# Forgetting-attention layer with RMS norms, gated output and gated embedding add

A Trainium2 kernel in raw Bass, and a series of changes to it. Each change is traced through the code, then its result is given.

The kernel loads x, scales it by the pre-norm weight and splits it into high and low float32r halves `xh` and `xl`, so that each projection is three matmuls per 128-row slice. After the V and forget-gate stage, eight steps, one per head pair, walk a list from `step_order`: the tensor engine computes logits, transposes ("turn") and weighs probabilities, and fills in the next pair's Q and K blocks, while the scalar and vector engines evacuate, exponentiate and split. PSUM banks 0–3 hold logits, 4–5 turned chunks, 6 the weighted sum and 7 the Q/K block. A `TAIL` list finishes the last pair, and the z, output, norm and gate stages reuse the banks and `lp`. Every cross-engine order is a semaphore increment on a finished instruction and a `wait_ge` on a running count.

## The inputs

The reference program's inputs, by name, type and shape:

~~~text
x: float32 [1, 1024, 1024]
p: float32 [1, 1, 1024, 256]
ln_pre: float32 [1, 1024]
ln_post: float32 [1, 1024]
fox_w_in: float32 [1, 1024, 4112]
fox_b_f: float32 [1, 16]
fox_w_out: float32 [1, 1024, 1024]
s5_w_in: float32 [0, 1024, 2048]
s5_lambda_re: float32 [0, 64, 64]
s5_lambda_im: float32 [0, 64, 64]
s5_log_dt: float32 [0, 64]
s5_b_re: float32 [0, 64, 64, 16]
s5_b_im: float32 [0, 64, 64, 16]
s5_c_re: float32 [0, 64, 16, 64]
s5_c_im: float32 [0, 64, 16, 64]
s5_d: float32 [0, 1024]
s5_w_glu: float32 [0, 1024, 1024]
s5_b_glu: float32 [0, 1024]
s5_w_out: float32 [0, 1024, 1024]
ple_w_proj: float32 [1, 256, 1024]
ple_w_gate: float32 [1, 1024, 1024]
ple_b_gate: float32 [1, 1024]
~~~

## The kernel

This version passes the check below.

~~~python
from contextlib import ExitStack
import numpy as np
import concourse.bass as bass
from concourse import mybir
from concourse.alu_op_type import AluOpType as ALU
F32 = mybir.dt.float32
F32R = mybir.dt.float32r
BF16 = mybir.dt.bfloat16
ACT = mybir.ActivationFunctionType
P = 128
D = 1024
T = 1024
KT = D // P
TT = T // P
HEADS = 16
HD = 64
PAIRS = HEADS // 2
QUADS = HEADS // 4
VC = 4 * HD + 4
PLE = 256
PK = PLE // P
EPS = 1e-6
NEG = -1e30
BIG = 3e38
HALF = 512
GW = 256
GROUPS = T // GW
UNITS = 2 * GROUPS
SCALE = HD ** -0.5
MMS = 3
W_HALF = (0, 1, 0)
M_HALF = (0, 0, 1)
BLOCK = KT * MMS
QK_BLOCKS = 4
U_Z = 2 * PAIRS
U_Y = U_Z + KT
U_G = U_Y + KT
U_END = U_G + KT
CHUNKS = [(g, r, c) for g in range(GROUPS) for r in range(2) for c in range(g + 1)]
NCH = len(CHUNKS)
LAG = CHUNKS.index((GROUPS - 1, 0, 0))
def chunks_until(g, r):
    return CHUNKS.index((g, r, g)) + 1
def step_order(first=False, last=False):
    def chunks_of(j):
        g = GROUPS - 1 if j < 2 else (j - 2) // 2
        back = int(j < 2)
        return [] if first and back else [(back, n) for n, (a, r, _) in enumerate(CHUNKS) if (a, r) == (g, j % 2)]
    chain = [x for j in range(TT) for x in chunks_of(j)] + [(0, LAG)]
    order, at, filled = [], 0, 0
    for j in range(TT):
        mine = chunks_of(j)
        order.append(("logits", j))
        if not mine:
            order.append(("exp", j))
        goal = (j + 1) * QK_BLOCKS * BLOCK // TT
        for q in range(max(1, len(mine))):
            if mine:
                if first and at == 0:
                    order.append(("turn", *chain[0]))
                if j % 2 and q == len(mine) - 1:
                    order.append(("scale", j))
                order.append(("turn", *chain[at + 1]))
                if q == 0:
                    order.append(("exp", j))
                    if j % 2 and q == len(mine) - 1:
                        order.remove(("exp", j))
                        order.insert(order.index(("scale", j)), ("exp", j))
            until = goal if q >= len(mine) - 1 else filled + (goal - filled) // (len(mine) - q)
            while filled < until and not last:
                m1 = min(until, (filled // BLOCK + 1) * BLOCK)
                order.append(("fill", filled, m1))
                filled = m1
                if filled % BLOCK == 0:
                    order.append(("block", filled // BLOCK - 1))
            if mine:
                order.append(("weigh", *chain[at]))
                at += 1
        if ("scale", j) not in order:
            order.append(("scale", j))
    return order
TAIL = [x for n in range(LAG, NCH) for x in ([("turn", 0, n + 1)] if n + 1 < NCH else []) + [("weigh", 0, n)]]
def key_width(j):
    w = (j + 1) * P
    return w, (1 if w <= HALF else 2)
PLACES = 4
PLACE_W = [(TT - PLACES + 1 + s) * P for s in range(PLACES)]
PLACE_AT = [sum(PLACE_W[:s]) for s in range(PLACES)]
HEAD_W = sum(PLACE_W)
def build(nc, x_nat, x_t, wv, w_all, w_ple, p_t, f_bias, g_pre, g_post, b_gate, scratch, out_t):
    with ExitStack() as ctx:
        def sb(name, shape, dt):
            return ctx.enter_context(nc.sbuf_tensor(name, shape, dt))
        def sem(name):
            return ctx.enter_context(nc.semaphore(name))
        xh = sb("xh", [P, KT, T], F32R)
        xl = sb("xl", [P, KT, T], F32R)
        qk = sb("qk", [P, 2, 4, T], F32R)
        vs = sb("vs", [P, TT, 2, P], F32R)
        pt = sb("pt", [P, 2, 2, 2, GW], F32R)
        wraw = sb("wraw", [P, KT * P], F32)
        wsp = sb("wsp", [P, 2, 2, KT * P], F32R)
        vo = sb("vo", [P, PAIRS, T], F32)
        lp = sb("lp", [P, 2 * HEAD_W], F32)
        cb = sb("cb", [P, 2, T], F32)
        rstd_b = sb("rstd_b", [P, T], F32)
        ident = sb("ident", [P, P], F32)
        ident16 = sb("ident16", [P, P], BF16)
        mask16 = sb("mask16", [P, P], BF16)
        ones = sb("ones", [P, P], F32)
        zeros = sb("zeros", [P, P], F32)
        fl = sb("fl", [P, TT, HEADS], F32)
        vecs = sb("vecs", [P, 3, KT], F32)
        bf = sb("bf", [HEADS, 1], F32)
        col = sb("col", [P, 4, TT], F32)
        nmax = sb("nmax", [P, 2 * TT], F32)
        rsum = sb("rsum", [P, 2 * TT], F32)
        rinv = sb("rinv", [P, 2 * TT], F32)
        oc = sb("oc", [P, 2, GW], F32)
        ps = ctx.enter_context(nc.psum_tensor("ps", [P, 8, HALF], F32))
        SB, TB, OB, PB = 0, 4, 6, 7
        g_pre_sb, g_post_sb, b_gate_sb = (vecs[:, i, :] for i in range(3))
        wv_raw = [lp[:, i * KT * VC:(i + 1) * KT * VC].rearrange("p (k n) -> p k n", k=KT) for i in range(2)]
        x_nat_sb = [lp[:, 2 * KT * VC:2 * KT * VC + D], cb[:, 0, :]]
        square_out = cb[:, 1, :]
        wv_sp = qk[:].rearrange("p a b t -> p (a b t)")[:, 0:KT * 2 * VC].rearrange("p (k h n) -> p k h n", k=KT, h=2)
        diag = lp[:, 2 * HEAD_W - TT * P:].rearrange("p (t n) -> p t n", t=TT)
        gate_work = [lp[0:HEADS, i * T:(i + 1) * T] for i in range(4)]
        work = [lp[:, i * T:(i + 1) * T] for i in range(2)]
        x_res = [lp[:, (2 + i) * T:(3 + i) * T] for i in range(2)]
        ple_raw = [lp[:, 4 * T + i * PK * P:4 * T + (i + 1) * PK * P] for i in range(2)]
        ple_sp = vs[:].rearrange("p a b n -> p (a b n)")[:, 0:4 * PK * P].rearrange("p (i h n) -> p i h n", i=2, h=2)
        p_sp = qk[:, 0, :, :].rearrange("p (h k) t -> p h k t", h=2)
        sq_sum = cb[:, 0, :]
        def f32(ap):
            return ap.bitcast(F32)
        def banks(bank, n=2):
            return ps[:, bank:bank + n, :].rearrange("p b n -> p (b n)")
        def lp_at(r, j):
            at = r * HEAD_W + PLACE_AT[j % PLACES]
            return lp[:, at:at + (j + 1) * P]
        x_in = [sem(f"x_in{k}") for k in range(KT)]
        x_nat_in = [sem(f"x_nat_in{i}") for i in range(2)]
        wv_in = [sem(f"wv_in{i}") for i in range(2)]
        x_res_in = [sem(f"x_res_in{i}") for i in range(2)]
        ple_in = [sem(f"ple_in{i}") for i in range(2)]
        out_done = [sem(f"out_done{i}") for i in range(2)]
        p_in = [sem(f"p_in{i}") for i in range(PK)]
        (vecs_in, w_in, cb_in, gates_out) = map(sem, ("vecs_in", "w_in", "cb_in", "gates_out"))
        (zeros_set, const_set, x_hi, x_lo, wv_hi, wv_lo, wv_used, v_ready, v_used_act, v_used_dve) = map(sem, (
            "zeros_set", "const_set", "x_hi", "x_lo", "wv_hi", "wv_lo", "wv_used", "v_ready", "v_used_act", "v_used_dve"))
        (squares, col_act, col_dve, diag_set, rstd_spread, rstd_set, fl_turned, gate_act, gate_dve) = map(sem, (
            "squares", "col_act", "col_dve", "diag_set", "rstd_spread", "rstd_set", "fl_turned", "gate_act", "gate_dve"))
        (w_hi, w_lo, block_ready, block_scaled, block_hi, block_lo) = map(sem, (
            "w_hi", "w_lo", "block_ready", "block_scaled", "block_hi", "block_lo"))
        (logits_ready, logits_set, probs_set, sums_inverted, probs_scaled) = map(sem, (
            "logits_ready", "logits_set", "probs_set", "sums_inverted", "probs_scaled"))
        (turned, pt_hi, pt_lo, pv_done, o_copied, o_added, vs_hi, vs_lo) = map(sem, (
            "turned", "pt_hi", "pt_lo", "pv_done", "o_copied", "o_added", "vs_hi", "vs_lo"))
        (chunk_ready, z_scaled, z_sig, z_mul, oz_set, oz_hi, oz_lo, p_hi, p_lo) = map(sem, (
            "chunk_ready", "z_scaled", "z_sig", "z_mul", "oz_set", "oz_hi", "oz_lo", "p_hi", "p_lo"))
        (y_set, sq_set, sq_added, sum_ready, x1_scaled, x1_set, x1_hi, x1_lo) = map(sem, (
            "y_set", "sq_set", "sq_added", "sum_ready", "x1_scaled", "x1_set", "x1_hi", "x1_lo"))
        (ple_hi, ple_lo, ple_ready, g_sig, g_mul, g_add, sq_clear) = map(sem, (
            "ple_hi", "ple_lo", "ple_ready", "g_sig", "g_mul", "g_add", "sq_clear"))
        act_passed, dve_passed = sem("act_passed"), sem("dve_passed")
        block = ctx.enter_context(nc.Block())
        def later(c):
            return not (isinstance(c, int) and c < 2)
        def wait_apart(eng, passed):
            eng.sem_inc(passed, 1)
        @block.sync
        def _(sp):
            def load_w(u, first=False):
                if not first:
                    sp.wait_ge(w_lo, u)
                sp.dma_start(wraw[:], w_all[bass.ds(u, 1), :, :].rearrange("o p n -> p (o n)")).then_inc(w_in, 16)
            def load_gates(pr):
                for r in range(2):
                    sp.dma_start(cb[:, r, :], scratch[bass.ds(pr * 2 + r, 1), :].to_broadcast([P, T])).then_inc(cb_in, 16)
            for i, v in enumerate((g_pre, g_post, b_gate)):
                sp.dma_start(vecs[:, i, :], v).then_inc(vecs_in, 16)
            sp.dma_start(bf[:], f_bias).then_inc(vecs_in, 16)
            sp.dma_start(vo[:, 0, :], x_t[0, :, :]).then_inc(x_in[0], 16)
            sp.dma_start(wv_raw[0], wv[0, :, :, :]).then_inc(wv_in[0], 16)
            for k in range(1, KT):
                sp.dma_start(vo[:, k, :], x_t[k, :, :]).then_inc(x_in[k], 16)
            sp.dma_start(wv_raw[1], wv[1, :, :, :]).then_inc(wv_in[1], 16)
            load_w(0, first=True)
            for t in range(TT):
                if t >= 2:
                    sp.wait_ge(squares, t - 1)
                sp.dma_start(x_nat_sb[t % 2], x_nat[t, :, :]).then_inc(x_nat_in[t % 2], 16)
            for c in range(2, QUADS):
                sp.wait_ge(wv_lo, (c - 1) * KT // 2)
                sp.dma_start(wv_raw[c % 2], wv[c, :, :, :]).then_inc(wv_in[c % 2], 16)
            load_w(1)
            sp.wait_ge(gate_dve, 6)
            sp.dma_start(scratch, gate_work[0]).then_inc(gates_out, 16)
            sp.wait_ge(gates_out, 16)
            load_gates(0)
            load_w(2)
            load_w(3)
            with sp.Fori(0, PAIRS - 1) as pr:
                load_w(pr * 2 + 4)
                load_w(pr * 2 + 5)
                sp.wait_ge(logits_set, (pr + 1) * 2 * TT)
                load_gates(pr + 1)
            sp.wait_ge(logits_set, PAIRS * 2 * TT)
            for k in range(PK):
                sp.dma_start(cb[:, k, :], p_t[k, :, :]).then_inc(p_in[k], 16)
            with sp.Fori(U_Z + 2, U_G + 2) as u:
                load_w(u)
            sp.wait_ge(sq_added, KT)
            def load_ple(c, par):
                if later(c):
                    sp.wait_ge(ple_lo, c - 1)
                sp.dma_start(ple_raw[par], w_ple[bass.ds(c, 1), :, :].rearrange("o p n -> p (o n)")).then_inc(ple_in[par], 16)
            load_ple(0, 0)
            load_ple(1, 1)
            for c in range(KT):
                if c >= 2:
                    sp.wait_ge(x1_set, c - 1)
                sp.dma_start(x_res[c % 2], x_t[c, :, :]).then_inc(x_res_in[c % 2], 16)
            def store(c, par):
                sp.wait_ge(g_add, c + 1)
                sp.dma_start(out_t[bass.ds(c, 1), :, :].rearrange("o p n -> p (o n)"), work[par]).then_inc(out_done[par], 16)
            with sp.Fori(0, KT // 2 - 1) as i:
                for h in range(2):
                    load_w(i * 2 + U_G + 2 + h)
                    load_ple(i * 2 + 2 + h, h)
                    store(i * 2 + h, h)
            for c in (KT - 2, KT - 1):
                store(c, c % 2)
            for par in range(2):
                sp.wait_ge(out_done[par], KT // 2 * 16)
        @block.gpsimd
        def _(pool):
            nc.gpsimd.memset(zeros[:], 0.0).then_inc(zeros_set, 1)
            nc.gpsimd.memset(ones[:], 1.0).then_inc(const_set, 1)
            pool.wait_ge(zeros_set, 1)
            nc.gpsimd.affine_select(out=ident[:], in_=zeros[:], compare_op=ALU.not_equal, fill=1.0, base=0,
                                    pattern=[[-1, P]], channel_multiplier=1).then_inc(const_set, 1)
            nc.gpsimd.affine_select(out=mask16[:], in_=zeros[:], compare_op=ALU.is_ge, fill=NEG, base=0,
                                    pattern=[[-1, P]], channel_multiplier=1).then_inc(const_set, 1)
            pool.wait_ge(const_set, 2)
            nc.gpsimd.tensor_copy(ident16[:], ident[:]).then_inc(const_set, 1)
            with pool.Fori(0, PAIRS) as pr:
                for g in range(GROUPS):
                    for r in range(2):
                        head = slice(HD * r, HD * r + HD)
                        if g == 0 and r == 0:
                            pool.wait_ge(vs_lo, (pr + 1) * 2)
                        pool.wait_ge(o_copied, pr * UNITS + 2 * g + r + 1)
                        dst = vo[head, bass.ds(pr, 1), g * GW:(g + 1) * GW].rearrange("p o n -> p (o n)")
                        nc.gpsimd.tensor_tensor(dst, oc[head, 0, :], oc[head, 1, :], ALU.add).then_inc(o_added, 1)
            pool.wait_ge(o_added, PAIRS * UNITS)
            def gate_o(c, par):
                pool.wait_ge(z_mul, c + 1)
                o = vo[:, bass.ds(c, 1), :].rearrange("p o n -> p (o n)")
                nc.gpsimd.tensor_tensor(o, o, work[par], ALU.mult).then_inc(oz_set, 1)
            with pool.Fori(0, KT // 2) as i:
                for h in range(2):
                    gate_o(i * 2 + h, h)
            for c in range(KT):
                pool.wait_ge(x_res_in[c % 2], (c // 2 + 1) * 16)
                pool.wait_ge(x1_scaled, c + 1)
                nc.gpsimd.tensor_tensor(vo[:, c, :], vo[:, c, :], x_res[c % 2], ALU.add).then_inc(x1_set, 1)
        @block.tensor
        def _(pe):
            mm = nc.tensor.matmul
            pe.wait_ge(const_set, 4)
            def v_chunk(c):
                for k in range(KT):
                    pe.wait_ge(x_lo, k + 1)
                    if k % 2 == 0:
                        pe.wait_ge(wv_lo, c * (KT // 2) + k // 2 + 1)
                    for t in range(TT):
                        if k == 0 and not isinstance(c, int):
                            pe.wait_ge((v_used_act, v_used_dve)[t % 2], (c - 1) * (TT // 2) + t // 2 + 1)
                        for n in range(MMS):
                            m = mm(ps[:, t, 0:VC], (xh, xl)[M_HALF[n]][:, k, t * P:(t + 1) * P], wv_sp[:, k, W_HALF[n], :],
                                   start=(k == 0 and n == 0), stop=(k == KT - 1 and n == MMS - 1))
                        if k == KT - 1:
                            m.then_inc(v_ready, 1)
                    if k % 2 and k < KT - 1:
                        m.then_inc(wv_used, 1)
            v_chunk(0)
            with pe.Fori(1, QUADS) as c:
                v_chunk(c)
            for used in (v_used_act, v_used_dve):
                pe.wait_ge(used, QUADS * TT // 2)
            def spread_rstd():
                for n in range(2):
                    m = mm(ps[:, 2 + n, :], ones[:], diag[:, 4 * n:4 * n + 4, :].rearrange("p t n -> p (t n)"),
                           start=True, stop=True)
                m.then_inc(rstd_spread, 1)
            for t in range(TT):
                m = nc.tensor.transpose(ps[0:HEADS, t // 4, (t % 4) * P:(t % 4 + 1) * P], fl[:, t, :], ident[:])
            m.then_inc(fl_turned, 1)
            pe.wait_ge(diag_set, 1)
            spread_rstd()
            def project(par, n, m0, m1, bank):
                for m in range(m0, m1):
                    k, e = divmod(m, MMS)
                    last = mm(ps[:, bank, :], wsp[:, par, W_HALF[e], k * P:(k + 1) * P],
                              (xh, xl)[M_HALF[e]][:, k, n * HALF:(n + 1) * HALF], start=(m == 0), stop=(m == BLOCK - 1))
                return last
            def qk_part(pr, f0, f1):
                b, m0 = divmod(f0, BLOCK)
                if m0 == 0:
                    if b % 2 == 0:
                        pe.wait_ge(w_lo, pr * 2 + b // 2 + 1)
                    if not (isinstance(pr, int) and pr == 0 and b == 0):
                        pe.wait_ge(block_lo, pr * QK_BLOCKS + b)
                last = project(b // 2, b % 2, m0, m0 + f1 - f0, PB)
                if m0 + f1 - f0 == BLOCK:
                    last.then_inc(block_ready, 1)
            for b in range(QK_BLOCKS):
                qk_part(0, b * BLOCK, (b + 1) * BLOCK)
            def logits(pr, par, j, first):
                w, nb = key_width(j)
                part = w // nb
                cols = max(part, 2 * P)
                if j == 0:
                    pe.wait_ge(block_lo, (pr + 1) * QK_BLOCKS)
                if not first:
                    pe.wait_ge(logits_set, pr * 2 * TT + 2 * j)
                for e in range(MMS):
                    for b in range(nb):
                        for r in range(2):
                            head = slice(HD * r, HD * r + HD)
                            mm(ps[:, SB + 2 * r + b, 0:cols], qk[head, par, W_HALF[e], j * P:(j + 1) * P],
                               qk[head, par, 2 + M_HALF[e], b * part:b * part + cols],
                               start=(e == 0), stop=(e == MMS - 1 and b < nb - 1), skip_group_check=True)
                for r in range(2):
                    mm(ps[:, SB + 2 * r + nb - 1, part - P:part], ident16[:], mask16[:], start=False, stop=True,
                       skip_group_check=True).then_inc(logits_ready, 1)
            def turn(pr, n):
                g, r, c = CHUNKS[n]
                if c == 0:
                    pe.wait_ge(probs_scaled, pr * 2 * TT + (2 * g + 1) * 2 + r + 1)
                if not isinstance(pr, int) or pr * NCH + n >= 2:
                    pe.wait_ge(pt_lo, pr * NCH + n - 1)
                for i in range(2):
                    for q in range(2):
                        key, query = 2 * c + i, 2 * g + q
                        src = zeros[:] if key > query else lp_at(r, query)[:, key * P:(key + 1) * P]
                        m = nc.tensor.transpose(ps[:, TB + n % 2, i * GW + q * P:i * GW + (q + 1) * P], src, ident[:])
                m.then_inc(turned, 1)
            def weigh(pr, n):
                g, r, c = CHUNKS[n]
                if c == 0:
                    if g == 0 and r == 0:
                        pe.wait_ge(vs_lo, pr * 2 + 1)
                    if not (isinstance(pr, int) and pr == 0 and g == 0 and r == 0):
                        pe.wait_ge(o_copied, pr * UNITS + 2 * g + r)
                if g == 1 and r == 0 and c == 1:
                    pe.wait_ge(vs_lo, pr * 2 + 2)
                pe.wait_ge(pt_lo, pr * NCH + n + 1)
                for i in range(2):
                    for h in range(2):
                        m = mm(ps[:, OB, 0:GW], vs[:, 2 * c + i, r, :], pt[:, n % 2, h, i, :],
                               start=(c == 0 and i == 0 and h == 0), stop=(c == g and i == 1 and h == 1))
                m.then_inc(pv_done, 1)
            def step(pr, par, first=False, last=False):
                for what, *a in step_order(first, last):
                    if what == "logits":
                        logits(pr, par, a[0], first and a[0] == 0)
                    elif what == "turn":
                        turn(pr - a[0], a[1])
                    elif what == "fill":
                        qk_part(pr + 1, a[0], a[1])
                    elif what == "weigh":
                        weigh(pr - a[0], a[1])
            step(0, 0, first=True)
            with pe.Fori(0, (PAIRS - 2) // 2) as i:
                step(i * 2 + 1, 1)
                step(i * 2 + 2, 0)
            step(PAIRS - 1, (PAIRS - 1) % 2, last=True)
            for what, _, n in TAIL:
                (turn if what == "turn" else weigh)(PAIRS - 1, n)
            def whole(u, par, split=None):
                pe.wait_ge(w_lo, u + 1)
                for n in range(2):
                    for k in range(KT):
                        if split is not None and n == 0:
                            pe.wait_ge(split, k + 1)
                        last = project(par, n, k * MMS, (k + 1) * MMS, 2 * par + n)
                last.then_inc(chunk_ready, 1)
            pe.wait_ge(logits_set, PAIRS * 2 * TT)
            whole(U_Z, 0)
            whole(U_Z + 1, 1)
            with pe.Fori(1, KT // 2) as i:
                for h in range(2):
                    pe.wait_ge(z_mul, i * 2 + h - 1)
                    whole(i * 2 + h + U_Z, h)
            pe.wait_ge(z_mul, KT)
            whole(U_Y, 0, split=oz_lo)
            whole(U_Y + 1, 1)
            with pe.Fori(1, KT // 2) as i:
                for h in range(2):
                    pe.wait_ge(y_set, i * 2 + h - 1)
                    whole(i * 2 + h + U_Y, h)
            pe.wait_ge(sq_added, KT)
            for t in range(TT):
                m = mm(ps[:, 6, t:t + 1], sq_sum[:, t * P:(t + 1) * P], ones[:, 0:1], start=True, stop=True)
            m.then_inc(sum_ready, 1)
            def embed(c, par):
                pe.wait_ge(ple_lo, c + 1)
                for n in range(2):
                    for m in range(PK * MMS):
                        k, e = divmod(m, MMS)
                        last = mm(ps[:, 4 + 2 * par + n, :], ple_sp[:, par, W_HALF[e], k * P:(k + 1) * P],
                                  p_sp[:, M_HALF[e], k, n * HALF:(n + 1) * HALF],
                                  start=(m == 0), stop=(m == PK * MMS - 1))
                last.then_inc(ple_ready, 1)
            pe.wait_ge(p_lo, PK)
            embed(0, 0)
            pe.wait_ge(y_set, KT)
            pe.wait_ge(diag_set, 2)
            spread_rstd()
            embed(1, 1)
            whole(U_G, 0, split=x1_lo)
            pe.wait_ge(rstd_set, 2)
            whole(U_G + 1, 1)
            with pe.Fori(1, KT // 2) as i:
                for h in range(2):
                    pe.wait_ge(g_mul, i * 2 + h - 1)
                    embed(i * 2 + h, h)
                    whole(i * 2 + h + U_G, h)
        @block.scalar
        def _(act):
            A = nc.scalar.activation
            act.wait_ge(vecs_in, 4 * 16)
            def wv_split(c, par, kk, c_int):
                if kk == 0:
                    act.wait_ge(wv_in[par], (c_int // 2 + 1) * 16)
                if c_int > 0:
                    if kk < KT // 2 - 1:
                        act.wait_ge(wv_used, (c_int - 1) * (KT // 2 - 1) + kk + 1)
                    else:
                        act.wait_ge(v_ready, c_int * TT)
                A(wv_sp[:, 2 * kk:2 * kk + 2, 0, :], wv_raw[par][:, 2 * kk:2 * kk + 2, :], ACT.Copy).then_inc(wv_hi, 1)
            for k in range(KT):
                act.wait_ge(x_in[k], 16)
                A(xh[:, k, :], vo[:, k, :], ACT.Copy, scale=g_pre_sb[:, k:k + 1]).then_inc(x_hi, 1)
                if k % 2 == 0:
                    wv_split(0, 0, k // 2, 0)
            for t in range(TT):
                act.wait_ge(x_nat_in[t % 2], (t // 2 + 1) * 16)
                if t > 0:
                    act.wait_ge(squares, t)
                A(square_out, x_nat_sb[t % 2], ACT.Square, accum_out=col[:, 0, t:t + 1]).then_inc(squares, 1)
            def root(which):
                act.wait_ge(col_dve, which * 5 + 1)
                A(col[:, 3, :], col[:, 1, :], ACT.Ln).then_inc(col_act, 1)
                act.wait_ge(col_act, which * 2 + 1)
                A(col[:, 2, :], col[:, 3, :], ACT.Exp, scale=-0.5).then_inc(col_act, 1)
            root(0)
            for c in range(QUADS):
                if c + 1 < QUADS:
                    for kk in range(KT // 2 - 1):
                        wv_split(c + 1, (c + 1) % 2, kk, c + 1)
                if c == 0:
                    act.wait_ge(col_dve, 5)
                for t in range(0, TT, 2):
                    act.wait_ge(v_ready, c * TT + t + 1)
                    A(vo[:, 2 * c:2 * c + 2, t * P:(t + 1) * P], ps[:, t, 0:2 * P].rearrange("p (a n) -> p a n", a=2),
                      ACT.Copy, scale=col[:, 2, t:t + 1])
                    A(fl[:, t, 4 * c:4 * c + 4], ps[:, t, 2 * P:VC], ACT.Copy, scale=col[:, 2, t:t + 1]).then_inc(v_used_act, 1)
                if c + 1 < QUADS:
                    wv_split(c + 1, (c + 1) % 2, KT // 2 - 1, c + 1)
            def w_split(u, par, before, count):
                act.wait_ge(w_in, (u + 1) * 16)
                if before is not None:
                    act.wait_ge(before, count)
                A(wsp[:, par, 0, :], wraw[:], ACT.Copy).then_inc(w_hi, 1)
            w_split(0, 0, None, 0)
            w_split(1, 1, None, 0)
            act.wait_ge(gate_dve, 2)
            A(gate_work[2], gate_work[2], ACT.Exp).then_inc(gate_act, 1)
            act.wait_ge(gate_act, 1)
            A(gate_work[3], gate_work[2], ACT.Ln, bias=1.0).then_inc(gate_act, 1)
            def block_split(pr, par, b):
                act.wait_ge(block_scaled, pr * QK_BLOCKS + b + 1)
                A(qk[:, par, 2 * (b // 2), (b % 2) * HALF:(b % 2 + 1) * HALF], ps[:, PB, :], ACT.Copy).then_inc(block_hi, 1)
            for b in range(QK_BLOCKS):
                block_split(0, 0, b)
                if b == 1:
                    w_split(2, 0, block_ready, 2)
            def exp(pr, j):
                for r in range(2):
                    act.wait_ge(logits_set, pr * 2 * TT + 2 * j + r + 1)
                    A(lp_at(r, j), lp_at(r, j), ACT.Exp, scale=-1.0, bias=nmax[:, 2 * j + r:2 * j + r + 1],
                      accum_out=rsum[:, 2 * j + r:2 * j + r + 1]).then_inc(probs_set, 1)
            def turned_hi(pr, n):
                act.wait_ge(turned, pr * NCH + n + 1)
                if not isinstance(pr, int) or pr * NCH + n >= 2:
                    act.wait_ge(pv_done, pr * NCH + n - 1)
                A(pt[:, n % 2, 0, :, :], ps[:, TB + n % 2, :].rearrange("p (i n) -> p i n", i=2), ACT.Copy).then_inc(pt_hi, 1)
            def o_copy(pr, n):
                g, r, c = CHUNKS[n]
                if c < g:
                    return
                unit = pr * UNITS + 2 * g + r
                act.wait_ge(pv_done, pr * NCH + n + 1)
                if not isinstance(pr, int) or unit >= 2:
                    act.wait_ge(o_added, unit - 1)
                head = slice(HD * r, HD * r + HD)
                A(oc[head, 0, :], ps[0:HD, OB, 0:GW], ACT.Copy)
                A(oc[head, 1, :], ps[HD:P, OB, 0:GW], ACT.Copy).then_inc(o_copied, 1)
            def v_split(pr, first):
                if not first:
                    act.wait_ge(pv_done, pr * NCH)
                for t0, t1 in ((0, 2), (2, TT)):
                    src = vo[:, bass.ds(pr, 1), t0 * P:t1 * P].rearrange("p o (s d) -> p (o s) d", d=HD)
                    wait_apart(act, act_passed)
                    A(vs[:, t0:t1, :, 0:HD].rearrange("p t r d -> p (t r) d"), src, ACT.Copy).then_inc(vs_hi, 1)
            def step(pr, par, first=False, last=False):
                for what, *a in step_order(first, last):
                    if what == "logits":
                        if a[0] == 0:
                            w_split(pr * 2 + 3, 1, block_ready, (pr + 1) * QK_BLOCKS)
                        if a[0] == 2:
                            v_split(pr, first)
                        if a[0] == 5 and not last:
                            w_split(pr * 2 + 4, 0, block_ready, (pr + 1) * QK_BLOCKS + 2)
                    elif what == "exp":
                        exp(pr, a[0])
                    elif what == "turn":
                        turned_hi(pr - a[0], a[1])
                    elif what == "block":
                        block_split(pr + 1, 1 - par, a[0])
                    elif what == "weigh":
                        o_copy(pr - a[0], a[1])
            act.wait_ge(v_used_dve, QUADS * TT // 2)
            act.wait_ge(v_used_act, QUADS * TT // 2)
            step(0, 0, first=True)
            with act.Fori(0, (PAIRS - 2) // 2) as i:
                step(i * 2 + 1, 1)
                step(i * 2 + 2, 0)
            step(PAIRS - 1, (PAIRS - 1) % 2, last=True)
            for what, _, n in TAIL:
                (turned_hi if what == "turn" else o_copy)(PAIRS - 1, n)
            def z_chunk(c, par):
                act.wait_ge(chunk_ready, c + 1)
                w_split(c + U_Z + 2, par, None, 0)
                act.wait_ge(z_scaled, c + 1)
                if later(c):
                    act.wait_ge(oz_set, c - 1)
                A(work[par], banks(2 * par), ACT.Sigmoid).then_inc(z_sig, 1)
            act.wait_ge(o_copied, PAIRS * UNITS)
            z_chunk(0, 0)
            z_chunk(1, 1)
            for k in range(PK):
                act.wait_ge(p_in[k], 16)
                A(p_sp[:, 0, k, :], cb[:, k, :], ACT.Copy).then_inc(p_hi, 1)
            with act.Fori(1, KT // 2) as i:
                for h in range(2):
                    z_chunk(i * 2 + h, h)
            for k in range(KT):
                act.wait_ge(oz_set, k + 1)
                A(xh[:, k, :], vo[:, k, :], ACT.Copy).then_inc(oz_hi, 1)
            def y_chunk(c, par):
                act.wait_ge(chunk_ready, c + KT + 1)
                y = vo[:, bass.ds(c, 1), :].rearrange("p o n -> p (o n)")
                wait_apart(act, act_passed)
                A(y, banks(2 * par), ACT.Copy).then_inc(y_set, 1)
                w_split(c + U_Y + 2, par, None, 0)
                act.wait_ge(y_set, c + 1)
                if later(c):
                    act.wait_ge(sq_added, c - 1)
                wait_apart(act, act_passed)
                A(work[par], y, ACT.Square).then_inc(sq_set, 1)
            y_chunk(0, 0)
            y_chunk(1, 1)
            with act.Fori(1, KT // 2) as i:
                for h in range(2):
                    y_chunk(i * 2 + h, h)
            root(1)
            def ple_split(c, par):
                act.wait_ge(ple_in[par], (c - par + 2) * 8)
                if later(c):
                    act.wait_ge(ple_ready, c - 1)
                A(ple_sp[:, par, 0, :], ple_raw[par], ACT.Copy).then_inc(ple_hi, 1)
            ple_split(0, 0)
            ple_split(1, 1)
            for k in range(KT):
                act.wait_ge(x1_set, k + 1)
                A(xh[:, k, :], vo[:, k, :], ACT.Copy).then_inc(x1_hi, 1)
            def g_chunk(c, par, more=True):
                act.wait_ge(chunk_ready, c + 2 * KT + 1)
                if more:
                    w_split(c + U_G + 2, par, None, 0)
                    ple_split(c + 2, par)
                if later(c):
                    act.wait_ge(out_done[par], (c - par) * 8)
                wait_apart(act, act_passed)
                A(work[par], banks(2 * par), ACT.Sigmoid,
                  bias=b_gate_sb[:, bass.ds(c, 1)]).then_inc(g_sig, 1)
            g_chunk(0, 0)
            g_chunk(1, 1)
            with act.Fori(1, KT // 2 - 1) as i:
                for h in range(2):
                    g_chunk(i * 2 + h, h)
            g_chunk(KT - 2, 0, more=False)
            g_chunk(KT - 1, 1, more=False)
        @block.vector
        def _(dve):
            tt, ts, stt = nc.vector.tensor_tensor, nc.vector.tensor_scalar, nc.vector.scalar_tensor_tensor
            def lo(out, whole, hi, done):
                tt(out, whole, f32(hi), ALU.subtract).then_inc(done, 1)
            def factors(which, sums, ready, count):
                n = which * 5
                mean, factor, work_ = (col[:, i, :] for i in (1, 2, 3))
                dve.wait_ge(ready, count)
                ts(mean, sums, 1.0 / D, EPS, ALU.mult, ALU.add).then_inc(col_dve, 1)
                dve.wait_ge(col_act, which * 2 + 2)
                tt(work_, factor, factor, ALU.mult).then_inc(col_dve, 1)
                dve.wait_ge(col_dve, n + 2)
                tt(work_, work_, mean, ALU.mult).then_inc(col_dve, 1)
                dve.wait_ge(col_dve, n + 3)
                ts(work_, work_, -0.5, 1.5, ALU.mult, ALU.add).then_inc(col_dve, 1)
                dve.wait_ge(col_dve, n + 4)
                tt(factor, factor, work_, ALU.mult).then_inc(col_dve, 1)
                dve.wait_ge(col_dve, n + 5)
                dve.wait_ge(const_set, 4)
                tt(diag, ident[:, None, :].to_broadcast([P, TT, P]), factor[:, :, None].to_broadcast([P, TT, P]),
                   ALU.mult).then_inc(diag_set, 1)
            dve.wait_ge(vecs_in, 4 * 16)
            def wv_lo_part(c, kk):
                dve.wait_ge(wv_hi, c * (KT // 2) + kk + 1)
                k = slice(2 * kk, 2 * kk + 2)
                lo(wv_sp[:, k, 1, :], wv_raw[c % 2][:, k, :], wv_sp[:, k, 0, :], wv_lo)
            for k in range(KT):
                dve.wait_ge(x_hi, k + 1)
                stt(out=xl[:, k, :], in0=vo[:, k, :], scalar=g_pre_sb[:, k:k + 1], in1=f32(xh[:, k, :]),
                    op0=ALU.mult, op1=ALU.subtract).then_inc(x_lo, 1)
                if k % 2 == 0:
                    wv_lo_part(0, k // 2)
            factors(0, col[:, 0, :], squares, TT)
            for c in range(QUADS):
                if c + 1 < QUADS:
                    for kk in range(KT // 2 - 1):
                        wv_lo_part(c + 1, kk)
                for t in range(1, TT, 2):
                    dve.wait_ge(v_ready, c * TT + t + 1)
                    ts(vo[:, 2 * c:2 * c + 2, t * P:(t + 1) * P], ps[:, t, 0:2 * P].rearrange("p (a n) -> p a n", a=2),
                       col[:, 2, t:t + 1], None, ALU.mult)
                    ts(fl[:, t, 4 * c:4 * c + 4], ps[:, t, 2 * P:VC], col[:, 2, t:t + 1], None, ALU.mult).then_inc(v_used_dve, 1)
                if c + 1 < QUADS:
                    wv_lo_part(c + 1, KT // 2 - 1)
            def w_split(u, par):
                dve.wait_ge(w_hi, u + 1)
                lo(wsp[:, par, 1, :], wraw[:], wsp[:, par, 0, :], w_lo)
            w_split(0, 0)
            w0, w1, w2, w3 = gate_work
            dve.wait_ge(fl_turned, 1)
            ts(w1, ps[0:HEADS, 0:2, :].rearrange("p b n -> p (b n)"), bf[:], None, ALU.add).then_inc(gate_dve, 1)
            dve.wait_ge(gate_dve, 1)
            stt(out=w2, in0=w1, scalar=-1.0, in1=w1, op0=ALU.mult, op1=ALU.min).then_inc(gate_dve, 1)
            w_split(1, 1)
            dve.wait_ge(rstd_spread, 1)
            nc.vector.tensor_copy(rstd_b[:], banks(2)).then_inc(rstd_set, 1)
            dve.wait_ge(gate_act, 2)
            stt(out=w2, in0=w1, scalar=0.0, in1=w3, op0=ALU.min, op1=ALU.subtract).then_inc(gate_dve, 1)
            nc.vector.memset(w0, 1.0).then_inc(gate_dve, 1)
            dve.wait_ge(gate_dve, 4)
            nc.vector.tensor_tensor_scan(w1, w0, w2, 0.0, ALU.mult, ALU.add).then_inc(gate_dve, 1)
            dve.wait_ge(gate_dve, 5)
            ts(w0, w1, -1.0 / SCALE, None, ALU.mult).then_inc(gate_dve, 1)
            def block_scale(pr, b):
                dve.wait_ge(block_ready, pr * QK_BLOCKS + b + 1)
                tt(ps[:, PB, :], ps[:, PB, :], rstd_b[:, (b % 2) * HALF:(b % 2 + 1) * HALF], ALU.mult).then_inc(block_scaled, 1)
            def block_rest(pr, par, b):
                dve.wait_ge(block_hi, pr * QK_BLOCKS + b + 1)
                half = slice((b % 2) * HALF, (b % 2 + 1) * HALF)
                lo(qk[:, par, 2 * (b // 2) + 1, half], ps[:, PB, :], qk[:, par, 2 * (b // 2), half], block_lo)
            dve.wait_ge(rstd_set, 1)
            for b in range(QK_BLOCKS):
                block_scale(0, b)
                block_rest(0, 0, b)
                if b == 1:
                    w_split(2, 0)
            def logits(pr, j, first):
                w, nb = key_width(j)
                if j == 0:
                    dve.wait_ge(cb_in, (pr + 1) * 32)
                for r in range(2):
                    if j >= PLACES:
                        dve.wait_ge(turned, pr * NCH + chunks_until((j - PLACES) // 2, r))
                    elif not first:
                        dve.wait_ge(turned, (pr - 1) * NCH + chunks_until((j + PLACES) // 2, r))
                    dve.wait_ge(logits_ready, pr * 2 * TT + 2 * j + r + 1)
                    wait_apart(dve, dve_passed)
                    src = ps[:, SB + 2 * r:SB + 2 * r + nb, 0:w // nb]
                    nc.vector.tensor_tensor_reduce(
                        out=lp_at(r, j).rearrange("p (b n) -> p b n", b=nb), in0=src,
                        in1=cb[:, r, 0:w].rearrange("p (b n) -> p b n", b=nb), scale=-SCALE, scalar=BIG,
                        op0=ALU.add, op1=ALU.min, accum_out=nmax[:, 2 * j + r:2 * j + r + 1]).then_inc(logits_set, 1)
            def scale(pr, j):
                for r in range(2):
                    n = 2 * j + r
                    dve.wait_ge(probs_set, pr * 2 * TT + n + 1)
                    nc.vector.reciprocal(rinv[:, n:n + 1], rsum[:, n:n + 1]).then_inc(sums_inverted, 1)
                for r in range(2):
                    n = 2 * j + r
                    dve.wait_ge(sums_inverted, pr * 2 * TT + n + 1)
                    ts(lp_at(r, j), lp_at(r, j), rinv[:, n:n + 1], None, ALU.mult).then_inc(probs_scaled, 1)
            def turned_lo(pr, n):
                dve.wait_ge(pt_hi, pr * NCH + n + 1)
                lo(pt[:, n % 2, 1, :, :], ps[:, TB + n % 2, :].rearrange("p (i n) -> p i n", i=2), pt[:, n % 2, 0, :, :], pt_lo)
            def v_split(pr):
                for i, (t0, t1) in enumerate(((0, 2), (2, TT))):
                    dve.wait_ge(vs_hi, pr * 2 + i + 1)
                    src = vo[:, bass.ds(pr, 1), t0 * P:t1 * P].rearrange("p o (s d) -> p (o s) d", d=HD)
                    v = vs[:, t0:t1, :, :].rearrange("p t r d -> p (t r) d")
                    lo(v[:, :, HD:P], src, v[:, :, 0:HD], vs_lo)
            def step(pr, par, first=False, last=False):
                waiting = None
                for what, *a in step_order(first, last):
                    if what == "logits":
                        if a[0] == 0:
                            w_split(pr * 2 + 3, 1)
                        if a[0] == 2:
                            v_split(pr)
                        if a[0] == 5 and not last:
                            w_split(pr * 2 + 4, 0)
                        logits(pr, a[0], first)
                    elif what == "scale":
                        scale(pr, a[0])
                    elif what == "turn":
                        turned_lo(pr - a[0], a[1])
                    elif what == "block":
                        block_scale(pr + 1, a[0])
                        waiting = a[0]
                        continue
                    elif what == "fill" and waiting is None:
                        continue
                    if waiting is not None:
                        block_rest(pr + 1, 1 - par, waiting)
                        waiting = None
                if waiting is not None:
                    block_rest(pr + 1, 1 - par, waiting)
            step(0, 0, first=True)
            with dve.Fori(0, (PAIRS - 2) // 2) as i:
                step(i * 2 + 1, 1)
                step(i * 2 + 2, 0)
            step(PAIRS - 1, (PAIRS - 1) % 2, last=True)
            for what, _, n in TAIL:
                if what == "turn":
                    turned_lo(PAIRS - 1, n)
            def z_chunk(c, par):
                w_split(c + U_Z + 2, par)
                z = banks(2 * par)
                dve.wait_ge(chunk_ready, c + 1)
                tt(z, z, rstd_b[:], ALU.mult).then_inc(z_scaled, 1)
                dve.wait_ge(z_sig, c + 1)
                tt(work[par], z, work[par], ALU.mult).then_inc(z_mul, 1)
            z_chunk(0, 0)
            z_chunk(1, 1)
            for k in range(PK):
                dve.wait_ge(p_hi, k + 1)
                lo(p_sp[:, 1, k, :], cb[:, k, :], p_sp[:, 0, k, :], p_lo)
            with dve.Fori(1, KT // 2) as i:
                for h in range(2):
                    z_chunk(i * 2 + h, h)
            for k in range(KT):
                dve.wait_ge(oz_hi, k + 1)
                lo(xl[:, k, :], vo[:, k, :], xh[:, k, :], oz_lo)
            nc.vector.memset(sq_sum, 0.0).then_inc(sq_clear, 1)
            dve.wait_ge(sq_clear, 1)
            def y_chunk(c, par):
                w_split(c + U_Y + 2, par)
                dve.wait_ge(sq_set, c + 1)
                if not (isinstance(c, int) and c == 0):
                    dve.wait_ge(sq_added, c)
                tt(sq_sum, sq_sum, work[par], ALU.add).then_inc(sq_added, 1)
            y_chunk(0, 0)
            y_chunk(1, 1)
            with dve.Fori(1, KT // 2) as i:
                for h in range(2):
                    y_chunk(i * 2 + h, h)
            factors(1, ps[:, 6, 0:TT], sum_ready, 1)
            def ple_split(c, par):
                dve.wait_ge(ple_hi, c + 1)
                lo(ple_sp[:, par, 1, :], ple_raw[par], ple_sp[:, par, 0, :], ple_lo)
            ple_split(0, 0)
            ple_split(1, 1)
            dve.wait_ge(rstd_spread, 2)
            nc.vector.tensor_copy(rstd_b[:], banks(2)).then_inc(rstd_set, 1)
            dve.wait_ge(rstd_set, 2)
            for c in range(KT + 2):
                if c < KT:
                    y = vo[:, c, :]
                    stt(out=y, in0=y, scalar=g_post_sb[:, c:c + 1], in1=rstd_b[:], op0=ALU.mult,
                        op1=ALU.mult).then_inc(x1_scaled, 1)
                if c >= 2:
                    dve.wait_ge(x1_hi, c - 1)
                    lo(xl[:, c - 2, :], vo[:, c - 2, :], xh[:, c - 2, :], x1_lo)
            def g_chunk(c, par, more=True):
                if more:
                    w_split(c + U_G + 2, par)
                    ple_split(c + 2, par)
                dve.wait_ge(ple_ready, c + 1)
                dve.wait_ge(g_sig, c + 1)
                tt(work[par], banks(4 + 2 * par), work[par], ALU.mult).then_inc(g_mul, 1)
                dve.wait_ge(g_mul, c + 1)
                x1 = vo[:, bass.ds(c, 1), :].rearrange("p o n -> p (o n)")
                tt(work[par], work[par], x1, ALU.add).then_inc(g_add, 1)
            g_chunk(0, 0)
            g_chunk(1, 1)
            with dve.Fori(1, KT // 2 - 1) as i:
                for h in range(2):
                    g_chunk(i * 2 + h, h)
            g_chunk(KT - 2, 0, more=False)
            g_chunk(KT - 1, 1, more=False)
def chunks_of_columns(w):
    k, n = w.shape
    return np.ascontiguousarray(w.reshape(k // P, P, n // P, P).transpose(2, 1, 0, 3).reshape(n // P, P, k))
def kernel(**inputs):
    import concourse.bacc as bacc
    from concourse.bass_utils import run_bass_kernel_spmd
    a = {k: np.asarray(v) for k, v in inputs.items()}
    x, w_in = a["x"][0], a["fox_w_in"][0]
    wq, wk, wv, wz, wf = np.split(w_in, [D, 2 * D, 3 * D, 4 * D], axis=1)
    wv = np.concatenate([wv.reshape(D, QUADS, 4 * HD), wf.reshape(D, QUADS, 4)], axis=2)
    wv = np.ascontiguousarray(wv.reshape(KT, P, QUADS, VC).transpose(2, 1, 0, 3))
    q, k = chunks_of_columns(wq), chunks_of_columns(wk)
    qk = np.stack([q, k], axis=1).reshape(2 * PAIRS, P, D)
    w_all = np.concatenate([qk, chunks_of_columns(wz), chunks_of_columns(a["fox_w_out"][0]),
                            chunks_of_columns(a["ple_w_gate"][0])])
    by_tile = lambda v: np.ascontiguousarray(v.reshape(KT, P).T)
    arrays = {
        "x_nat": np.ascontiguousarray(x.reshape(TT, P, D)),
        "x_t": np.ascontiguousarray(x.T).reshape(KT, P, T),
        "wv": wv,
        "w_all": w_all,
        "w_ple": chunks_of_columns(a["ple_w_proj"][0]),
        "p_t": np.ascontiguousarray(a["p"][0, 0].T).reshape(PK, P, T),
        "f_bias": np.ascontiguousarray(a["fox_b_f"][0].reshape(HEADS, 1)),
        "g_pre": by_tile(a["ln_pre"][0]),
        "g_post": by_tile(a["ln_post"][0]),
        "b_gate": by_tile(a["ple_b_gate"][0]),
    }
    nc = bacc.Bacc("TRN2", target_bir_lowering=False, num_devices=1)
    aps = {n: nc.dram_tensor(n, v.shape, F32, kind="ExternalInput").ap() for n, v in arrays.items()}
    scratch = nc.dram_tensor("scratch", (HEADS, T), F32, kind="Internal").ap()
    out_t = nc.dram_tensor("out_t", (KT, P, T), F32, kind="ExternalOutput").ap()
    build(nc, **aps, scratch=scratch, out_t=out_t)
    r = run_bass_kernel_spmd(nc, [arrays], core_ids=[0])
    out = r.results[0]["out_t"]
    return np.ascontiguousarray(out.reshape(D, T).T).reshape(1, T, D)
~~~

## The check

Each version is built for the chip and then run in the instruction-level simulator with its race detector on. The run must end, and the outputs must be finite and agree with the reference within bounds. A version can fail by a data race (a PSUM bank conflict among them), a semaphore race, a deadlock, NaN or inf, wrong values, a read of memory that it has not written, or a refusal by the build. The simulator fills memory that was never written with NaN and refuses most reads of bytes that still belong to an earlier tile.

## Change 1, to the kernel above

This one passes the check and is taken as given; a later change starts from it.

~~~diff
--- before.py
+++ after.py
@@ -378,8 +378,19 @@
                 step(i * 2 + 1, 1)
                 step(i * 2 + 2, 0)
             step(PAIRS - 1, (PAIRS - 1) % 2, last=True)
-            for what, _, n in TAIL:
-                (turn if what == "turn" else weigh)(PAIRS - 1, n)
+            for what, *a in TAIL:
+                if what == "turn":
+                    turn(PAIRS - 1, a[1])
+                elif what == "weigh":
+                    weigh(PAIRS - 1, a[1])
+                else:
+                    if a[0] == 0:
+                        pe.wait_ge(logits_set, PAIRS * 2 * TT)
+                        pe.wait_ge(w_lo, U_Z + 1)
+                    n, m0 = divmod(a[0], BLOCK)
+                    m = project(0, n, m0, m0 + a[1] - a[0], n)
+                    if a[1] == 2 * BLOCK:
+                        m.then_inc(chunk_ready, 1)
             def whole(u, par, split=None):
                 pe.wait_ge(w_lo, u + 1)
                 for n in range(2):
~~~

## Change 2, on top of change 1

~~~diff
--- before.py
+++ after.py
@@ -41,45 +41,47 @@
 LAG = CHUNKS.index((GROUPS - 1, 0, 0))
 def chunks_until(g, r):
     return CHUNKS.index((g, r, g)) + 1
+FILL = (8, 8, 18, 18, 14, 14, 8, 8)
+FILL_TO = [sum(FILL[:j + 1]) for j in range(TT)]
 def step_order(first=False, last=False):
     def chunks_of(j):
         g = GROUPS - 1 if j < 2 else (j - 2) // 2
         back = int(j < 2)
         return [] if first and back else [(back, n) for n, (a, r, _) in enumerate(CHUNKS) if (a, r) == (g, j % 2)]
-    chain = [x for j in range(TT) for x in chunks_of(j)] + [(0, LAG)]
-    order, at, filled = [], 0, 0
+    order, filled = [], 0
+    def fill(until):
+        nonlocal filled
+        while filled < until and not last:
+            m1 = min(until, (filled // BLOCK + 1) * BLOCK)
+            order.append(("fill", filled, m1))
+            filled = m1
+            if filled % BLOCK == 0:
+                order.append(("block", filled // BLOCK - 1))
+    if first:
+        fill(BLOCK)
     for j in range(TT):
         mine = chunks_of(j)
+        following = chunks_of(j + 1) if j + 1 < TT else [(0, LAG)]
         order.append(("logits", j))
+        start = filled
+        for q, chunk in enumerate(mine):
+            ahead = mine[q + 1] if q + 1 < len(mine) else following[0] if j % 2 == 0 else None
+            if ahead:
+                order.append(("turn", *ahead))
+            if q == 0:
+                order.append(("exp", j))
+            fill(start + (FILL_TO[j] - start) * (q + 1) // len(mine))
+            order.append(("weigh", *chunk))
         if not mine:
             order.append(("exp", j))
-        goal = (j + 1) * QK_BLOCKS * BLOCK // TT
-        for q in range(max(1, len(mine))):
-            if mine:
-                if first and at == 0:
-                    order.append(("turn", *chain[0]))
-                if j % 2 and q == len(mine) - 1:
-                    order.append(("scale", j))
-                order.append(("turn", *chain[at + 1]))
-                if q == 0:
-                    order.append(("exp", j))
-                    if j % 2 and q == len(mine) - 1:
-                        order.remove(("exp", j))
-                        order.insert(order.index(("scale", j)), ("exp", j))
-            until = goal if q >= len(mine) - 1 else filled + (goal - filled) // (len(mine) - q)
-            while filled < until and not last:
-                m1 = min(until, (filled // BLOCK + 1) * BLOCK)
-                order.append(("fill", filled, m1))
-                filled = m1
-                if filled % BLOCK == 0:
-                    order.append(("block", filled // BLOCK - 1))
-            if mine:
-                order.append(("weigh", *chain[at]))
-                at += 1
-        if ("scale", j) not in order:
-            order.append(("scale", j))
+            fill(FILL_TO[j])
+        order.append(("scale", j))
+        if j % 2 and following:
+            order.append(("turn", *following[0]))
     return order
-TAIL = [x for n in range(LAG, NCH) for x in ([("turn", 0, n + 1)] if n + 1 < NCH else []) + [("weigh", 0, n)]]
+TAIL = [x for n in range(LAG, NCH) for x in
+        ([("turn", 0, n + 1)] if n + 1 < NCH else []) +
+        [("fill", (n - LAG) * 2 * BLOCK // (NCH - LAG), (n + 1 - LAG) * 2 * BLOCK // (NCH - LAG)), ("weigh", 0, n)]]
 def key_width(j):
     w = (j + 1) * P
     return w, (1 if w <= HALF else 2)
@@ -399,8 +401,6 @@
                             pe.wait_ge(split, k + 1)
                         last = project(par, n, k * MMS, (k + 1) * MMS, 2 * par + n)
                 last.then_inc(chunk_ready, 1)
-            pe.wait_ge(logits_set, PAIRS * 2 * TT)
-            whole(U_Z, 0)
             whole(U_Z + 1, 1)
             with pe.Fori(1, KT // 2) as i:
                 for h in range(2):
@@ -552,8 +552,11 @@
                 step(i * 2 + 1, 1)
                 step(i * 2 + 2, 0)
             step(PAIRS - 1, (PAIRS - 1) % 2, last=True)
-            for what, _, n in TAIL:
-                (turned_hi if what == "turn" else o_copy)(PAIRS - 1, n)
+            for what, *a in TAIL:
+                if what == "turn":
+                    turned_hi(PAIRS - 1, a[1])
+                elif what == "weigh":
+                    o_copy(PAIRS - 1, a[1])
             def z_chunk(c, par):
                 act.wait_ge(chunk_ready, c + 1)
                 w_split(c + U_Z + 2, par, None, 0)
@@ -759,9 +762,9 @@
                 step(i * 2 + 1, 1)
                 step(i * 2 + 2, 0)
             step(PAIRS - 1, (PAIRS - 1) % 2, last=True)
-            for what, _, n in TAIL:
+            for what, *a in TAIL:
                 if what == "turn":
-                    turned_lo(PAIRS - 1, n)
+                    turned_lo(PAIRS - 1, a[1])
             def z_chunk(c, par):
                 w_split(c + U_Z + 2, par)
                 z = banks(2 * par)
~~~

The change rewrites `step_order` with a `FILL` schedule and later turns, and moves the `U_Z` projection from `whole(U_Z, 0)` into fill entries of `TAIL`. Two things are to be checked: whether every wait on `probs_scaled`, `turned`, `pt_lo` and `block_lo` is met by work earlier in the new order, and whether the `TAIL` fills cover both `U_Z` halves once, with `wsp` and banks 0–1 free.

A pair has 20 chunks. A turn with `c == 0` waits for the scale of row `2 * g + 1`: turns 0, 2, 6 and 12 are appended right behind scales 1, 3, 5 and 7, and turns 1, 4, 9 and 16 come one row later. Turn n always stands behind turn n-2 and weigh n-2, and ahead of weigh n, which covers `pt_lo` and `pv_done`. Logits 4 and 6 need up to 2 and 6 turned chunks, and turns 1 and 5 are listed in rows 2 and 5. Logits 0 and 2 need up to 12 and 20 of the previous pair, met in its row 7 and in row 1. A fill that opens a block follows the earlier "block" entry, whose `block_rest` raises `block_lo`. All these waits look backward.

The `TAIL` fills run (0, 6) to (42, 48): eight pieces of 6, four per half, into banks 0 and 1. `logits_set` at 128 frees those banks, and turns and weighs use 4–6. `wsp[:, 0]` holds unit 16 from step 6. Its next writer, `z_chunk(0, 0)`, waits for `chunk_ready` 1, which the fill with `a[1] == 2 * BLOCK` raises.

Verdict: it passes the check.

Result: the version passed the check.

## Change 3, on top of change 2

~~~diff
--- before.py
+++ after.py
@@ -401,6 +401,8 @@
                             pe.wait_ge(split, k + 1)
                         last = project(par, n, k * MMS, (k + 1) * MMS, 2 * par + n)
                 last.then_inc(chunk_ready, 1)
+            pe.wait_ge(logits_set, PAIRS * 2 * TT)
+            whole(U_Z, 0)
             whole(U_Z + 1, 1)
             with pe.Fori(1, KT // 2) as i:
                 for h in range(2):
~~~

After the `TAIL` loop, the tensor engine again waits on `logits_set` and calls `whole(U_Z, 0)` before `whole(U_Z + 1, 1)`. Two things are to be checked: whether `chunk_ready` rises once per chunk, so that each wait for `c + 1` names the chunk its reader uses, and whether `wsp[:, 0]` and banks 0–1 stay unchanged by other engines while `whole(U_Z, 0)` reads and writes them.

In the version it starts from, the `TAIL` fill ending at 48 equals `2 * BLOCK` and raises `chunk_ready` to 1 for `U_Z`. The added `whole(U_Z, 0)` ends in `last.then_inc(chunk_ready, 1)`, which makes 2, and `whole(U_Z + 1, 1)` makes 3. The scalar engine's `z_chunk(1, 1)` waits for 2 and reads unit 17, so from there every `chunk_ready` wait for `c + 1` names the chunk before the one used.

The break comes earlier, at `wsp[:, 0]`. `z_chunk(0, 0)` stands behind a wait for `o_copied` 64, which follows the last weigh, and waits for `chunk_ready` 1, which the `TAIL` fill already gave. Its `w_split(18, 0, None, 0)` then needs only `w_in` at 19 * 16 = 304, and the load behind it waits for `w_lo` 18 from step 7.

None of these counts follows a matmul of the added `whole(U_Z, 0)`, whose 48 matmuls come after that last weigh and read `wsp[:, 0]`. The Copy into `wsp[:, par, 0, :]` therefore overwrites unit 16 unordered against those reads. The vector engine's touch of banks 0–1 comes later, behind `w_hi` 19.

Verdict: it fails with a data race.

Result: the version failed with a data race.

~~~text
RaceCondition: Single-core race (core 0)
WRITE(wsp) without proper synchronization with prior op READ(wsp) which is PE instruction #3581, but this WRITE is only synchronized with PE instructions through #3578.
Prior Instruction I-2804 :  PE Matmult out=[dt.float32@ps_set:[[4096, 128], [1, 512]]] in=[dt.float32r@xl_set:[[8192, 128], [1, 512]], dt.float32r@wsp_set:[[4096, 128], [1, 128]]] start_tensor_calc=False stop_tensor_calc=False tile_size=(128, 128) tile_position=(0, 0) 
Current Instruction I-4510 : ACT Activation wait:S[w_in]>=304 out=[dt.float32r@wsp_set:[[4096, 128], [1, 1024]]] in=[dt.float32@wraw_set:[[1024, 128], [1, 1024]], 0, 1, 0] func=ActivationFunctionType.Copy  update:S[w_hi]++1
~~~

## Change 4, to the kernel above

~~~diff
--- before.py
+++ after.py
@@ -565,13 +565,11 @@
             def y_chunk(c, par):
                 act.wait_ge(chunk_ready, c + KT + 1)
                 y = vo[:, bass.ds(c, 1), :].rearrange("p o n -> p (o n)")
-                wait_apart(act, act_passed)
                 A(y, banks(2 * par), ACT.Copy).then_inc(y_set, 1)
                 w_split(c + U_Y + 2, par, None, 0)
                 act.wait_ge(y_set, c + 1)
                 if later(c):
                     act.wait_ge(sq_added, c - 1)
-                wait_apart(act, act_passed)
                 A(work[par], y, ACT.Square).then_inc(sq_set, 1)
             y_chunk(0, 0)
             y_chunk(1, 1)
~~~

The change drops both `wait_apart` calls in the scalar engine's `y_chunk`, so no `sem_inc` on `act_passed` stands ahead of its Copy or its Square. Two things are to be checked: whether each activation, addressing `vo` through `c`, can be built directly behind its register-valued waits, and whether the `chunk_ready`, `y_set` and `sq_added` waits alone order the accesses to `vo`, the banks and `work[par]`.

`act_passed` is raised by `wait_apart` and named in no `wait_ge`, so the two dropped increments released no engine. Each `wait_ge` is a statement of its own, and the offset `bass.ds(c, 1)` sits in the activation's operand. The scalar engine's `z_chunk` already issues waits for `c + 1` and `c - 1` directly ahead of its Sigmoid, and Pool's `gate_o` puts `pool.wait_ge(z_mul, c + 1)` directly ahead of an operation on `vo[:, bass.ds(c, 1), :]`. Both parts of the pattern are built without an increment between.

`chunk_ready` at `c + 9` counts eight z chunks and the output chunks up to `c`. `whole(U_Y, 0, split=oz_lo)` waited for `oz_lo` 8, so the vector engine's reads of `vo` are finished before the Copy overwrites it. Chunk `c + 2` reuses the banks only at `y_set` `c + 1`, which the Copy raises on completion, and the Square waits for that same count before reading `y`.

For chunks 0 and 1, `oz_set` 8 was already awaited in the `xh` loop, so Pool is done with `work`. From chunk 2, `sq_added` at `c - 1` shows that chunk `c - 2`, in the same `work[par]`, has been added.

Verdict: it passes the check.

Result: the version passed the check.
